# A change to a kernel

A Trainium2 kernel in raw Bass. Each change is traced through the code before it is run; then its result is given, and at the end why.

## The inputs

From the reference program:

~~~python
D_MODEL = 1024
BATCH = 1
SEQ = 256
DEPTH = 2
HEAD_DIM = 64
ROPE_THETA = 10000.0
NORM_EPS = 1e-6
Q_BLOCK = 128
NEG_INF = -1e30
NSA_Q_HEADS = 8
NSA_KV_HEADS = 2
NSA_GROUP = NSA_Q_HEADS // NSA_KV_HEADS
N_BRANCH = 3
CMP_LEN = 32
CMP_STRIDE = 16
CMP_HIDDEN = 256
SLC_LEN = 64
SLC_TOPN = 16
WIN_LEN = 512
FORCE_BONUS = 1e4
DIL_PAIRS = ((128, 1), (512, 4), (2048, 16))
DIL_N_GROUPS = len(DIL_PAIRS)
DIL_HEADS_PER_GROUP = 4
DIL_SLOT_HEADS = DIL_N_GROUPS * DIL_HEADS_PER_GROUP
DIL_MAX_WINDOW = max(w for w, _ in DIL_PAIRS)
SB_HEADS = D_MODEL // HEAD_DIM
D_FF = 2816
CONV_WIDTH = 3
NSA_Q_COLS = NSA_Q_HEADS * HEAD_DIM
NSA_KV_COLS = 2 * N_BRANCH * NSA_KV_HEADS * HEAD_DIM
NSA_GATE_COLS = NSA_Q_HEADS * N_BRANCH
DIL_COLS = 3 * DIL_SLOT_HEADS * HEAD_DIM
EVEN_IN = NSA_Q_COLS + NSA_KV_COLS + NSA_GATE_COLS + DIL_COLS
EVEN_OUT = NSA_Q_HEADS * HEAD_DIM + DIL_HEADS_PER_GROUP * HEAD_DIM
ODD_IN = 3 * SB_HEADS * HEAD_DIM
ODD_OUT = SB_HEADS * HEAD_DIM
def setup_inputs(seed: int = 0) -> dict:
    key = jax.random.key(seed)
    ks = jax.random.split(key, 13)
    n_even = (DEPTH + 1) // 2
    n_odd = DEPTH // 2
    f32 = jnp.float32
    def w(k, shape, fan_in):
        return jax.random.normal(k, shape, f32) * fan_in ** -0.5
    return {
        'x': jax.random.normal(ks[0], (BATCH, SEQ, D_MODEL), f32),
        'norm_g': 1.0 + 0.05 * jax.random.normal(ks[1], (DEPTH, 4, D_MODEL), f32),
        'even_w_in': w(ks[2], (n_even, D_MODEL, EVEN_IN), D_MODEL),
        'even_w_out': w(ks[3], (n_even, EVEN_OUT, D_MODEL), EVEN_OUT),
        'cmp_pe': 0.02 * jax.random.normal(ks[4], (n_even, 2, CMP_LEN, HEAD_DIM), f32),
        'cmp_w1': w(ks[5], (n_even, 2, CMP_LEN * HEAD_DIM, CMP_HIDDEN), CMP_LEN * HEAD_DIM),
        'cmp_w2': w(ks[6], (n_even, 2, CMP_HIDDEN, HEAD_DIM), CMP_HIDDEN),
        'odd_w_in': w(ks[7], (n_odd, D_MODEL, ODD_IN), D_MODEL),
        'odd_w_out': w(ks[8], (n_odd, ODD_OUT, D_MODEL), ODD_OUT),
        'ffn_w_up': w(ks[9], (DEPTH, D_MODEL, 2 * D_FF), D_MODEL),
        'ffn_conv_w': w(ks[10], (DEPTH, CONV_WIDTH, 2 * D_FF), CONV_WIDTH),
        'ffn_conv_b': 0.02 * jax.random.normal(ks[11], (DEPTH, 2 * D_FF), f32),
        'ffn_w_down': w(ks[12], (DEPTH, D_FF, D_MODEL), D_FF),
    }
def setup_inputs(seed=0):
    import zlib
    import numpy as np
    out = dict(_drawn_inputs(seed))
    spreads = {}
    factors = {}
    for name, (base, spread) in spreads.items():
        noise = np.random.default_rng([zlib.crc32(name.encode()), seed]).standard_normal(out[name].shape)
        drawn = base * np.exp(spread * noise) if base else spread * noise
        out[name] = jnp.asarray(drawn.astype(out[name].dtype))
    for name, factor in factors.items():
        out[name] = (out[name] * factor).astype(out[name].dtype)
    return out
~~~

## The kernel

This version passes the check below. Parts that the changes do not touch are left out, as marked.

~~~python
from contextlib import ExitStack
import numpy as np
import concourse.bass as bass
from concourse import mybir
F32 = mybir.dt.float32
F32R = mybir.dt.float32r
BF16 = mybir.dt.bfloat16
U32 = mybir.dt.uint32
ALU = mybir.AluOpType
ACT = mybir.ActivationFunctionType
AX = mybir.AxisListType
P = 128
SEQ = 256
TT = SEQ // P
D = 1024
KT = D // P
HD = 64
EPS = 1e-6
NEG = -1e30
NSA_HEADS = 8
# ... lines 21 to 25 left out
NC = (SEQ - CMP_LEN) // CMP_STRIDE + 1
CPAD = 32
NCP = 16
CM = P // NCP
# ... lines 30 to 34 left out
SLOTS = 4
# ... lines 36 to 40 left out
BLK = 512
UNIT = 4 * BLK
RING = 4
LOOK = 2
# ... lines 45 to 47 left out
EVEN_KT = (NSA_HEADS + SLOTS) * HD // P
STAGES = [("in0", 7 * 2 + 4), ("out0", 2 * EVEN_KT // 4), ("up0", UP_CHUNKS * 2), ("down0", 2 * FT // 4),
          ("in1", 6 * 2), ("out1", 2 * KT // 4), ("up1", UP_CHUNKS * 2), ("down1", 2 * FT // 4)]
FIRST_UNIT = {}
NUNITS = 0
for _name, _n in STAGES:
    FIRST_UNIT[_name] = NUNITS
    NUNITS += _n
TQ, TDQ, TDK, TSLC, TWIN = 0, 4, 10, 16, 17
RES = TT
V_KC, V_VC, V_SLC, V_WIN, V_DIL = 0, 128, 256, 384, 512
TABLES, LATE = 3, 6
def build(nc, x, weights, wgate, cmpw2, pe2, gpre, gpost, convw, rope, ropec, cmask, rows, masks, gcol, tri,
          out):
    ctx = ExitStack()
    with ctx:
# ... lines 64 to 70 left out
        xhi, xlo = xpair[:, :, 0, :], xpair[:, :, 1, :]
# ... lines 72 to 83 left out
        c_identf = top("c_identf", [P, P])
        c_identb = top("c_identb", [P, P], BF16)
# ... lines 86 to 99 left out
        qkT = sb("qkT", [P, 18, SEQ], F32, a)
        gates = sb("gates", [P, TT, NSA_HEADS * BRANCH], F32, a)
        kcT = sb("kcT", [P, 2, NCP], F32, a)
        vc = sb("vc", [P, CM, HD], F32, a)
        stat = sb("stat", [P, 4, 8], F32, a)
# ... lines 105 to 125 left out
        probs = sb("probs", [P, 3, 1024], F32, b)
        probsT = sb("probsT", [P, 3, 1024], F32, b)
# ... lines 128 to 132 left out
        b.close()
        a.close()
        hid_hi = sb("hid_hi", [P, FT, SEQ], F32R, a)
        hid_lo = sb("hid_lo", [P, FT, SEQ], F32R, a)
        conv = sb("conv", [P, 2, 4, SEQ], F32, a)
        act_g = sb("act_g", [P, 2, 2, SEQ], F32, a)
        hidf = sb("hidf", [P, 2, 2, SEQ], F32, a)
# ... lines 140 to 145 stand in the diff
            return ap.rearrange("p (r i) -> p i r", r=RES)
        SPLIT_ONCE = sum(1 for _, _, b1 in PIECES if b1 < 4)
        def piece_of(i):
            u, b0, b1 = PIECES[i]
            return u, slice(b0 * BLK, b1 * BLK), b1 == 4
        def pieces_until(i):
            return sum(1 for _, _, b1 in PIECES[:i + 1] if b1 < 4)
# ... lines 153 to 158 left out
        def row_half(t, c):
            return ROW_HALVES.index((t, c)) + 1
# ... lines 161 to 169 left out
        hi_done, lo_done, unit_used = sem("hi_done"), sem("lo_done"), sem("unit_used")
# ... lines 171 to 180 left out
        in_free_act = sem("in_free_act")
# ... lines 182 to 193 left out
        it_scores, it_max, it_exp, it_coef, it_scaled, it_turned, it_pT0, it_pT1, it_pv, ot_hi, ot_lo = (
            sem("it_" + s) for s in ("scores", "max", "exp", "coef", "scaled", "turned", "pT0", "pT1", "pv", "ot_hi",
                                     "ot_lo"))
        residue_rstd = sem("residue_rstd")
# ... lines 198 to 200 left out
        up_tok, up_staged, up_turned, up_copy, up_sum, up_ident, up_tap1, up_free, up_gelu, up_hf, up_hi, up_lo = (
            sem("up_" + s) for s in ("tok", "staged", "turned", "copy", "sum", "ident", "tap1", "free", "gelu", "hf", "hi", "lo"))
        EVEN_STEPS = [("unit", 0, 0), ("unit", 0, 1), ("gate",), ("unit", 1, 0), ("gateT",), ("x2T",), ("unit", 1, 1),
                      ("unit", 2, 0), ("cmp1", 0, 0), ("unit", 2, 1), ("turn", 1), ("cmp1", 0, 1),
                      ("unit", 3, 0), ("cmp1", 1, 0), ("turn", 2), ("unit", 3, 1), ("cmp1", 1, 1),
                      ("unit", 4, 0), ("turn", 3), ("hidT",), ("unit", 4, 1), ("cmp2",), ("unit", 5, 0),
                      ("turn", 4), ("kcT",), ("unit", 5, 1), ("cscore",), ("unit", 6, 0), ("turn", 5),
                      ("unit", 6, 1)]
        ODD_STEPS = [("unit", c, half) for c in range(6) for half in range(2)]
        ODD_TILE = {1: 0, 2: SB_HEADS // 2, 3: 4, 4: SB_HEADS // 2 + 4}
        EVEN_ACT = 3
        EVEN_ROT = 5
        ITEMS = [("dil", 2 * pair + e, t) for pair in range(SLOTS // 2) for t in reversed(range(TT)) for e in range(2)] + \
                [("nsa", i, t) for i in range(NSA_PER) for t in reversed(range(TT))]
        NI, ND = len(ITEMS), 2 * SLOTS
# ... lines 216 to 229 stand in the diff
        def wide_before(n):
            return sum(1 for m in range(n) if wide(m))
        def dil_groups(t):
            tok = slice(t * P, (t + 1) * P)
            widths = [(0, slice(0, SEQ)), (1, tok), (2, tok)] if t == 0 else [(1, tok), (2, tok), (0, slice(0, SEQ))]
            at, found = 0, []
            for g, keys in widths:
# ... lines 237 to 239 left out
        def ends(steps, first):
            u, found = first, {}
            for step in steps:
                if step[0] in ("unit", "cmp1"):
# ... lines 244 to 247 left out
        EVEN_END, ODD_END = ends(EVEN_STEPS, FIRST_UNIT["in0"]), ends(ODD_STEPS, FIRST_UNIT["in1"])
# ... lines 249 to 266 left out
        def exps_until(n):
            return sum(1 if kind == "dil" else 4 for kind, _, _ in ITEMS[:n + 1])
# ... lines 269 to 272 left out
        def _(sp):
# ... lines 274 to 282 left out
            for signal, dst, src in ((tables_in, mask_f, masks), (tables_in, c_rope[:], rope),
# ... lines 284 to 286 left out
                sp.dma_start(dst, src).then_inc(signal, 16)
            sp.wait_ge(pre_rstd, TT)
            half = P // RES
            for t in range(TT):
                for r in range(RES):
                    sp.dma_start(rstdr[t * half:(t + 1) * half, r:r + 1],
                                 rstd[r:P:RES, 0, t:t + 1]).then_inc(residue_rstd, 16)
# ... lines 294 to 308 left out
        def _(act):
# ... lines 310 to 314 left out
            def split(slot, at, wait_used):
                act.wait_ge(raw_in[slot], 16 * (at[1] - (1 if slot < HALVED else 0)))
                if wait_used:
                    act.wait_ge(unit_used, at[0] - (RING - 1))
                act.copy(whi[:, slot, :], raw[:, slot, :]).then_inc(hi_done, 1)
            def split_half(u, i):
                slot = u % RING
                if i == 0:
                    act.wait_ge(raw_in[slot], 16 * (u // RING + 1 - (1 if slot < HALVED else 0)))
                    act.wait_ge(unit_used, u - (RING - 1))
                act.copy(whi[:, slot, uhalf(i)], raw[:, slot, uhalf(i)]).then_inc(hi_done if i else first_hi, 1)
# ... lines 326 to 329 left out
            def split_piece(i):
                u, cols, done = piece_of(i)
                act.wait_ge(first_in[i], 16)
                act.copy(whi[:, u, cols], raw[:, u, cols]).then_inc(hi_done if done else first_hi, 1)
# ... lines 334 to 365 left out
            def pre_his(p, t):
                for c in range(2):
                    k0 = 0
                    if t == 0 and c == 0:
                        k0 = LEAD
                        act.wait_ge(lead_tr, p)
                        act.copy(xhi[:, 0:LEAD, 0:P], lead_rows(p)).then_inc(lead_hi, 1)
# ... lines 373 to 397 left out
            act.copy(wg_parts[:, :, 0:NSA_HEADS * BRANCH], c_wg[:]).then_inc(wg_done, 1)
# ... lines 399 to 402 left out
            row_squares(1, 1)
            load_gain(c_gpre, gpre, 1, gpre_in)
            load_gain(c_gpost, gpost, 0, gpost_in)
            def values_out(v0, bank, c0, c1, residue=False):
                for t in range(TT):
                    factor = rstdr[:, t:t + 1] if residue else rstd[:, 0, t:t + 1]
                    ins = act.activation(vbuf[:, t, v0:v0 + c1 - c0], ps[:, bank + t, c0:c1], ACT.Identity, scale=factor)
# ... lines 410 to 416 stand in the diff
                if kind == "dil":
                    act.activation(probs[:, s, 0:BLK], ps[:, n % 4, :], ACT.Exp, bias=stat[:, v, 0:1],
# ... lines 419 to 438 stand in the diff
                    if step not in (("unit", 0, 0), ("unit", 6, 1)):
                        split_ahead(u)
                    u += 1
                if step == ("unit", 6, 0):
                    split_ahead(u)
                    act.preload_act_table_set("exp_and_others")
                if step == ("unit", 0, 1):
                    act.wait_ge(unit_used, EVEN_END["unit", 0])
                    act.wait_ge(pre_rstd, TT)
                    for t in range(TT):
                        src = ps[:, t, 0:4 * HD].rearrange("p (k d) -> p k d", d=HD).unsqueeze(2)
                        act.activation(xn[:, 0, t * BLK:(t + 1) * BLK].rearrange("p (k e d) -> p k e d", e=2, d=HD),
                                       src.to_broadcast([P, 4, 2, HD]), ACT.Identity, scale=rstd[:, 0, t:t + 1])
                    values_out(V_SLC, 0, V_SLC, BLK)
                elif step == ("gate",):
                    act.wait_ge(gate_ready, 1)
                    act.copy(gatesT, ps[0:2 * CPAD, 7, 0:SEQ]).then_inc(gate_out, 1)
# ... lines 456 to 462 left out
                elif step == ("x2T",):
                    act.wait_ge(x2_turned, 1)
                    for par in range(2):
                        v = psh[par * HD:(par + 1) * HD, 12:16, :].rearrange("p k (m two) -> p k m two", two=2)
                        act.copy(x2[par * HD:(par + 1) * HD, :, :], v[:, :, :, par]).then_inc(x2_out, 1)
                elif step == ("unit", 1, 1):
                    act.wait_ge(xb_sum, 4)
                    act.wait_ge(xb_pad, 1)
                    act.copy(xb_parts[:, :, :, 0:2 * NC], xbf[:].rearrange("p a (k n) -> p a k n", k=CKT)).then_inc(xb_hid, 1)
                elif step[0] == "turn":
# ... lines 473 to 477 left out
                    if cuts[1]:
                        ins = act.copy(qkT[:, lo:lo + cuts[1], :].rearrange("p m (r i) -> p m r i", r=RES),
                                       psh[:, 8:8 + cuts[1], :].rearrange("p m (i r) -> p m r i", r=RES))
                    if cuts[1] < n:
                        ins = act.copy(qkT[:, lo + cuts[1]:lo + n, :], psh[:, 8 + cuts[1]:8 + n, :])
                    ins.then_inc(turned_out, 1)
                elif step == ("cmp1", 1, 1):
                    act.wait_ge(unit_used, EVEN_END["cmp1", 1])
                    act.copy(hid[:], ps[0:2 * CPAD, 6:8, 0:CMP_H]).then_inc(hid_out, 1)
                elif step == ("hidT",):
# ... lines 488 to 490 left out
                elif step == ("unit", 5, 1):
                    act.wait_ge(unit_used, EVEN_END["unit", 5])
                    act.wait_ge(rope_parts, TT * 5)
                    values_out(V_DIL, 2, 256, BLK)
                elif step == ("unit", 6, 1):
                    act.wait_ge(cs_step, 4)
# ... lines 497 to 518 stand in the diff
                pre(2 * layer + 1)
                act.wait_ge(late_in, 16 * LATE)
                act.preload_act_table_set("gelu_apprx_tanh_and_others")
                u0, k0 = FIRST_UNIT[f"up{layer}"], layer * UP_CHUNKS
                def identities(par, at, cofs):
                    b0 = up_bank(layer, par)
                    first = isinstance(at, int) and at == 0
                    if not first:
                        act.wait_ge(unit_used, u0 + 2 + 2 * at)
                        for bank in range(2):
                            act.copy(xn[:, par, bank * BLK:(bank + 1) * BLK].rearrange("p (m c) -> p m c", c=SEQ),
# ... lines 530 to 540 left out
                def hidden_hi(par, at, tile):
                    act.wait_ge(up_hf, 1 + k0 + 1 + at)
                    act.copy(hid_hi[:, tile, :], hidf[:, par]).then_inc(up_hi, 1)
                split_ahead(u0)
                act.wait_ge(up_tok, layer + 1)
                act.copy(xn[:, 0, 0:BLK], ps[:, UP_BANK[layer], :]).then_inc(up_staged, 1)
                act.wait_ge(unit_used, u0 + 2)
                for half in range(2):
                    cols = slice(half * SEQ, (half + 1) * SEQ)
                    act.copy(xn[:, 1, cols], ps[:, UP_BANK[layer] + 1, cols]).then_inc(up_staged, 1)
# ... lines 551 to 573 left out
            def sb_exp(n, hd):
                act.wait_ge(sb_absd, 2 * n + hd + 1)
                act.activation(sb_sp[:, n % 3, hd], sb_sp[:, n % 3, hd], ACT.Exp).then_inc(sb_exp1, 1)
# ... lines 577 to 579 left out
            def sb_weights(n, hd):
# ... lines 581 to 583 left out
                act.activation(sb_a[:, n % 2, hd], ps[:, sb_bank(n) + hd, 0:384], ACT.Exp).then_inc(sb_prob, 1)
            pre(2)
            u = FIRST_UNIT["in1"]
            for step in ODD_STEPS:
                if step[0] == "unit":
# ... lines 589 to 596 left out
                    if step[2] == 1:
# ... lines 598 to 603 left out
                        if c < 5:
                            act.wait_ge(unit_used, ODD_END["unit", c])
                        if c == 0:
                            act.copy(vbuf[:, :, 0:BLK], ps[:, 0:2, :]).then_inc(in_free_act, 1)
# ... lines 608 to 612 left out
            for n in range(NP):
# ... lines 614 to 618 left out
                if n == 0:
                    act.wait_ge(unit_used, ODD_END["unit", 5])
                    act.copy(vbuf[:, :, BLK:2 * BLK], ps[:, 6:8, :]).then_inc(in_free_act, 1)
# ... lines 622 to 629 left out
        def _(dve):
# ... lines 631 to 634 left out
            def split_half(u, i):
                slot = u % RING
                before = SPLIT_ONCE + u - (FIRST_UNIT["out0"] + LOOK)
                if i == 0:
                    dve.wait_ge(first_hi, before + 1)
                else:
                    dve.wait_ge(hi_done, u + 1)
                    dve.wait_ge(first_lo, before + 1)
                dve.tensor_tensor(wlo[:, slot, uhalf(i)], raw[:, slot, uhalf(i)], whi[:, slot, uhalf(i)].bitcast(F32),
                                  ALU.subtract).then_inc(lo_done if i else first_lo, 1)
# ... lines 645 to 652 left out
            def pre_gain(p):
                dve.wait_ge(gpre_in, 16 * p)
                dve.wait_ge(post_h, 2 * (p - 1) * TT + 1)
                dve.tensor_tensor(xn[:, 0, 0:BLK], h[:, 0, 0:BLK], c_gpre[:, 0:BLK], ALU.mult).then_inc(pre_hg, 1)
# ... lines 657 to 666 left out
            def pre_los(p, t):
                tok = slice(t * P, (t + 1) * P)
                for c in range(2):
# ... lines 670 to 676 left out
                    dve.tensor_tensor(xlo[:, 4 * c + k0:4 * c + 4, tok],
                                      ps[:, T_BANK[p] + 2 * t + c, k0 * P:].rearrange("p (k c) -> p k c", c=P),
                                      xhi[:, 4 * c + k0:4 * c + 4, tok].bitcast(F32), ALU.subtract).then_inc(pre_lo, 1)
            def post_gain(p, c, t):
                dve.wait_ge(post_sq, 4 * p + Y_ORDER[p].index((c, t)) + 1)
                dve.tensor_tensor(xn[:, t, colhalf(c)], ps[:, y_bank(p, t, c), :], c_gpost[:, colhalf(c)],
                                  ALU.mult).then_inc(post_yg, 1)
            def post_ms_of(p, t):
                dve.wait_ge(post_sq, 4 * p + Y_ORDER[p].index((1, t)) + 1)
# ... lines 686 to 723 left out
            def row_block_lo(k):
# ... lines 725 to 728 left out
                dve.scalar_tensor_tensor(xlo[:, k, 0:P], ps[:, ROW_BANK[k], 0:P], c_gcol[:, k:k + 1],
                                         xhi[:, k, 0:P].bitcast(F32), ALU.mult, ALU.subtract).then_inc(row_lo, 1)
# ... lines 731 to 736 left out
            def row_half_lo(t, c):
                dve.wait_ge(row_gain, row_half(t, c))
                dve.wait_ge(row_hi, ROW_K + row_half(t, c))
                tok = slice(t * P, (t + 1) * P)
                dve.tensor_tensor(xlo[:, 4 * c:4 * c + 4, tok], xn[:, t, colhalf(c)].rearrange("p (k c) -> p k c", c=P),
                                  xhi[:, 4 * c:4 * c + 4, tok].bitcast(F32), ALU.subtract).then_inc(row_lo, 1)
# ... lines 743 to 761 left out
            def rotate(c):
                bank = 2 * (c % 2)
                dve.wait_ge(unit_used, EVEN_END["unit", c])
# ... lines 765 to 767 left out
                for t in range(TT):
                    src = ps[:, bank + t, :].rearrange("p (h d) -> p h d", d=HD)
# ... lines 770 to 783 left out
            for step in EVEN_STEPS:
# ... lines 785 to 815 left out
                elif step == ("hidT",):
                    dve.wait_ge(hid_gelu, 1)
                    dve.wait_ge(vc_zero, 1)
                    for k in range(2):
                        src = hidT[:, 2 + k, :].rearrange("p (g n) -> p g n", g=2)
# ... lines 821 to 824 left out
                elif step == ("cmp2",):
# ... lines 826 to 828 left out
                    src = ps[0:2 * NC, 7, 0:HD]
# ... lines 830 to 839 left out
                elif step == ("kcT",):
                    dve.wait_ge(kc_turned, 1)
                    dve.wait_ge(kc_zero, 1)
                    for g in range(NSA_G):
                        rows = slice(g * HD, (g + 1) * HD)
                        ins = dve.tensor_copy(kcT[rows, g, 0:NC], ps[rows, 7, g * NC:(g + 1) * NC])
                    ins.then_inc(kc_out, 1)
                elif step == ("cscore",):
# ... lines 848 to 855 left out
                    dve.tensor_reduce(stc[:, 0, :], pcm[:, :, 0:NC], AX.X, ALU.max).then_inc(cs_step, 1)
# ... lines 857 to 860 left out
            def compressed_probs():
                dve.wait_ge(cs_exp, 1)
                dve.tensor_reduce(stc[:, 1, :], pcm[:, :, 0:NC], AX.X, ALU.add).then_inc(cs_step, 1)
# ... lines 864 to 866 left out
                for t in range(TT):
                    gv = gates[:, t, :].rearrange("p (g i b) -> p i g b", g=2, b=BRANCH)[:, :, :, 0]
                    o = slice(CM * t, CM * (t + 1))
# ... lines 870 to 872 left out
                dve.wait_ge(cs_step, 7)
                dve.tensor_tensor(pcm[:, :, 0:NC], pcm[:, :, 0:NC],
                                  stc[:, 2, :].unsqueeze(2).to_broadcast([P, TT * CM, NC]), ALU.mult).then_inc(cs_step, 1)
                dve.wait_ge(cs_step, 8)
                for t in range(TT):
                    o = slice(CM * t, CM * (t + 1))
                    ins = dve.tensor_tensor(pcm[:, o, 0:NC], pcm[:, o, 0:NC],
                                            c_cmask[:, 1, t, :].unsqueeze(1).to_broadcast([P, CM, NC]), ALU.mult)
# ... lines 881 to 893 stand in the diff
                k = 2 * BLK
                dve.wait_ge(it_turned, n + 1)
                if n >= 3:
                    dve.wait_ge(it_pv, n - 2)
                dve.tensor_copy(probsT[:, n % 3, BLK:k], ps[:, 5, 0:k - BLK]).then_inc(it_pT1, 1)
            def it_coefs(n):
                kind, j, t = ITEMS[n]
                v = n % 4
                dve.wait_ge(it_exp, exps_until(n))
                if kind == "dil":
                    dve.reciprocal(coef[:, v, 0:1], stat[:, v, 4:5]).then_inc(it_coef, 1)
                    return
                dve.reciprocal(coef[:, v, 0:4], stat[:, v, 4:8]).then_inc(it_coef, 1)
                dve.wait_ge(it_coef, coefs_until(n) - 1)
                gv = gates[:, t, :].rearrange("p (g i b) -> p g i b", g=2, b=BRANCH)[:, :, j, 1:3]
                dve.tensor_tensor(coef[:, v, 4:8].rearrange("p (g b) -> p g b", g=2),
                                  coef[:, v, 0:4].rearrange("p (g b) -> p g b", g=2), gv, ALU.mult).then_inc(it_coef, 1)
            def it_scale(n):
                kind, _, t = ITEMS[n]
                w, s, v = P * (t + 1), n % 3, n % 4
                dve.wait_ge(it_coef, coefs_until(n))
                if kind == "dil":
                    dve.tensor_scalar(probs[:, s, 0:BLK], probs[:, s, 0:BLK], coef[:, v, 0:1], None,
                                      ALU.mult).then_inc(it_scaled, 1)
                    return
                for m in range(4):
                    ins = dve.tensor_scalar(probs[:, s, m * w:(m + 1) * w], probs[:, s, m * w:(m + 1) * w],
                                            coef[:, v, 4 + m:5 + m], None, ALU.mult)
                ins.then_inc(it_scaled, 1)
            def tile_lo(tile):
# ... lines 924 to 960 stand in the diff
            plain_stage("out0", 2)
            junction(0)
            def ffn(layer):
                u0, k0 = FIRST_UNIT[f"up{layer}"], layer * UP_CHUNKS
                def sums(par, at):
                    for bank in range(2):
                        b0 = up_bank(layer, par) + 2 * bank
                        dve.wait_ge(up_copy, 2 * (at - 1) + (2 * layer * (UP_CHUNKS - 1) + bank + 1))
                        dve.tensor_tensor(ps[:, b0:b0 + 2, 0:SEQ], ps[:, b0:b0 + 2, 0:SEQ],
                                          xn[:, par, bank * BLK:(bank + 1) * BLK].rearrange("p (m c) -> p m c", c=SEQ),
# ... lines 971 to 1012 left out
            def sb_out(n):
                dve.wait_ge(sb_pv, n + 1)
                dve.tensor_copy(xhi[:, n, :], ps[:, 6 + n % 2, 0:SEQ]).then_inc(sb_ohi, 1)
# ... lines 1016 to 1054 left out
        def _(pool):
            pool.memset(c_mask[:, 0:2, :], 0.0).then_inc(warm_set, 1)
            pool.memset(mhalf[:], -0.5).then_inc(half_set, 1)
            pool.memset(c_identf[:], 0.0).then_inc(ident_zero, 1)
# ... lines 1059 to 1079 left out
            pool.wait_ge(unit_used, 2)
            pool.tensor_copy(c_mask[:], mask_f)
            pool.tensor_copy(c_identb[:], c_identf[:]).then_inc(mask_cast, 1)
# ... lines 1083 to 1136 left out
        def _(pe):
            def pre(p, t, halves=range(2)):
                for c in halves:
                    pe.wait_ge(pre_xn, normed_until(p, t) + c + 1)
                    for k in range(4 * c, 4 * c + 4):
# ... lines 1142 to 1145 left out
                        if t == 0 and k == 0:
                            ins.then_inc(unit_used, 1)
# ... lines 1148 to 1154 left out
            def tile_block(slot, b, kt, ohi, olo, t, out, start, stop):
                cols, tok = slice(b * BLK, (b + 1) * BLK), slice(t * P, (t + 1) * P)
# ... lines 1157 to 1167 left out
            def residue_unit(u):
# ... lines 1169 to 1172 left out
                ins.then_inc(unit_used, 1)
            def in_unit(u, bank, half, blocks=range(4)):
# ... lines 1175 to 1179 left out
                if blocks[-1] == 3:
                    ins.then_inc(unit_used, 1)
# ... lines 1182 to 1194 left out
            def channel_blocks(slot, at, b0, half):
# ... lines 1196 to 1201 left out
                ins.then_inc(unit_used, 1)
            def channel_unit(u, par, half):
                channel_blocks(u % RING, u, 4 * par, half)
            def first_units(u0, p, bank=0, tile_ready=None):
# ... lines 1206 to 1222 left out
                for t in range(TT):
# ... lines 1224 to 1235 left out
                    if t == TT - 1:
                        ins.then_inc(unit_used, 2)
# ... lines 1238 to 1250 left out
            def row_units():
# ... lines 1252 to 1295 left out
                ins.then_inc(unit_used, 2)
            def out_blocks(name, p, kts, ohi, olo, first, last, ready=None, tiles=range(TT)):
                u0 = FIRST_UNIT[name]
                for blk in range(first, last):
                    c, kt, u, b = blk // kts, blk % kts, u0 + blk // 4, blk % 4
                    if b == 0 or blk == first:
                        pe.wait_ge(lo_done, u + 1)
                    if ready is not None and c == 0:
                        ready(kt, tiles)
                    for t in tiles:
                        ins = tile_block(u % RING, b, kt, ohi, olo, t, ps[:, y_bank(p, t, c), :], kt == 0, kt == kts - 1)
                        if kt == kts - 1:
                            ins.then_inc(y_done[t], 1)
                        if blk == kts and b == 0 and t == 0:
                            ins.then_inc(unit_used, 1)
                    if b == 3 and tiles[-1] == TT - 1 and kt < kts - 1:
                        ins.then_inc(unit_used, 1)
# ... lines 1313 to 1324 left out
            def dil_qk(n):
                t = ITEMS[n][2]
                if n >= 4:
                    pe.wait_ge(it_exp, exps_until(n - 3))
                for g, keys, at in dil_groups(t):
                    for e in range(2):
                        hd = g * SLOTS + ITEMS[n + e][1]
                        rows = slice(HD * e, HD * e + HD)
                        pe.matmul(ps[:, n % 4 + e, at:at + keys.stop - keys.start],
                                  qkT[rows, TDQ + hd // 2, t * P:(t + 1) * P], qkT[rows, TDK + hd // 2, keys],
                                  start=at == 0, stop=False, skip_group_check=True)
                for e in range(2):
                    pe.matmul(ps[:, n % 4 + e, :], c_identb[:], c_mask[:, t:t + 2, :].rearrange("p m c -> p (m c)"),
# ... lines 1338 to 1367 stand in the diff
                pe.wait_ge(vc_zero, 2)
                for t in range(TT):
                    ins = pe.transpose(psq[:, 22 + t, :], pcm[:, CM * t:CM * (t + 1), :].rearrange("p m n -> p (m n)"),
                                       c_identf[:])
                ins.then_inc(pc_turned, 1)
            def tile_out(n, last):
                tile, t = TILE_OF[n], ITEMS[n][2]
# ... lines 1375 to 1383 stand in the diff
                for g, keys, at in dil_groups(t):
                    for kt in range(keys.start // P, keys.stop // P):
                        k = at // P + kt - keys.start // P
                        for e in range(2):
                            v0 = V_DIL + (g * SLOTS + ITEMS[n + e][1]) * HD
                            ins = pe.matmul(o[e * HD:(e + 1) * HD, :], vbuf[:, kt, v0:v0 + HD],
                                            probsT[:, (n + e) % 3, k * P:(k + 1) * P], start=k == 0,
                                            stop=k == BLK // P - 1, skip_group_check=True)
                ins.then_inc(it_pv, 2)
            def nsa_values(n):
# ... lines 1394 to 1400 stand in the diff
                        for g in range(NSA_G):
                            k, v0 = (2 * g + br) * (t + 1) + kt, (V_SLC, V_WIN)[br] + g * HD
                            ins = pe.matmul(o[g * HD:(g + 1) * HD, :], vbuf[:, kt, v0:v0 + HD],
                                            probsT[:, n % 3, k * P:(k + 1) * P], start=False,
                                            stop=br == 1 and kt == t, skip_group_check=True)
                ins.then_inc(it_pv, 1)
            u = FIRST_UNIT["in0"]
            for step in EVEN_STEPS:
                if step == ("unit", 6, 1):
                    pe.wait_ge(in_free_act, EVEN_ACT - 1)
                    dil_qk(0)
                if step[0] == "unit":
                    c, half = step[1:]
                    if c >= 2 and half == 0:
                        if c == 2:
                            pe.wait_ge(in_free_act, 1)
# ... lines 1417 to 1442 left out
                elif step == ("x2T",):
                    pe.wait_ge(in_free_act, 1)
                    pe.wait_ge(gate_out, 1)
                    for kg in range(4):
                        for t in range(TT):
                            src = xn[:, 0, t * BLK + kg * P:t * BLK + (kg + 1) * P]
# ... lines 1449 to 1462 left out
                elif step[0] == "cmp1":
                    kind, half = step[1:]
# ... lines 1465 to 1475 left out
                    ins.then_inc(unit_used, 1)
# ... lines 1477 to 1494 left out
                elif step == ("kcT",):
                    pe.wait_ge(kc_rot, 1)
                    pe.transpose(ps[:, 7, 0:2 * NC], kcr[:, 0:2, :].rearrange("p k d -> p (k d)"), c_identf[0:2 * NC, 0:2 * NC]).then_inc(kc_turned, 1)
# ... lines 1498 to 1507 left out
            def last_block(b):
                ins = residue_block((u - 1) % RING, b, 4 + b, False, b == 3)
                if b == 3:
                    ins.then_inc(unit_used, 1)
# ... lines 1512 to 1515 left out
            it_turn(0)
            dil_qk(2)
            last_block(2)
            it_turn(1)
            last_block(3)
            for n in range(2, ND, 2):
                if n + 2 < ND:
# ... lines 1523 to 1556 stand in the diff
            out_blocks("out0", 0, EVEN_KT, xhi, xlo, 7, 12, operand, (0,))
            out_blocks("out0", 0, EVEN_KT, xhi, xlo, 4, 12, operand, (1,))
            def ffn(layer):
                pre(2 * layer + 1, 0)
                u0, k0 = FIRST_UNIT[f"up{layer}"], layer * UP_CHUNKS
                def up_chunk(par, slots, at):
                    b0 = up_bank(layer, par)
# ... lines 1564 to 1566 left out
                for t in range(TT):
                    for m in range(4):
                        if t == 0 or m % 2 == 0:
                            pe.wait_ge(up_staged, (1 + TT) * layer + 1 + t + (m // 2 if t else 0))
                        ins = pe.transpose(ps[:, up_bank(layer, 0) + m, t * P:(t + 1) * P], xn[:, t, m * P:(m + 1) * P], c_identf[:])
# ... lines 1572 to 1584 left out
            def sb_scores(n):
# ... lines 1586 to 1588 left out
                for keys, toks in ((slice(0, P), slice(0, SEQ)), (slice(P, SEQ), slice(P, SEQ))):
                    for hd in range(2):
                        rows, c0 = slice(HD * hd, HD * hd + HD), keys.start + toks.start
                        pe.matmul(ps[:, sb_bank(n) + hd, c0:c0 + toks.stop - toks.start],
                                  qkT[rows, NP + n, keys], qkT[rows, n, toks], start=c0 == 0, stop=False,
                                  skip_group_check=True)
                for hd in range(2):
                    bank = sb_bank(n) + hd
                    ins = pe.matmul(psq[:, 4 * bank:4 * bank + 3:2, :], c_identb[:],
                                    c_mask[:, NG:NG + 1, 0:P].to_broadcast([P, 2, P]), start=False, stop=False,
                                    skip_group_check=True)
                ins.then_inc(sb_z, 1)
            def sb_sums(n):
                s = sb_bank(n)
                for hd in range(2):
                    pe.wait_ge(sb_spl, 2 * n + hd + 1)
                    for part in (sb_sphi, sb_splo):
                        pe.matmul(ps[:, s + hd, 0:384], tri_r[:, 0, :], part[:, n % 2, hd, :], start=False, stop=False,
                                  skip_group_check=True)
# ... lines 1608 to 1623 left out
            for step in ODD_STEPS:
                if step[0] == "unit":
# ... lines 1626 to 1629 left out
                    if c >= 2 and half == 0:
                        if c == 2:
                            pe.wait_ge(in_free_act, EVEN_ACT + 1)
# ... lines 1633 to 1644 left out
            for n in range(NP):
# ... lines 1646 to 1653 left out
                if n == 1:
                    pe.wait_ge(in_free_act, EVEN_ACT + 2)
# ... lines 1656 to 1664 left out
def lay_out(x, norm_g, even_w_in, even_w_out, cmp_pe, cmp_w1, cmp_w2, odd_w_in, odd_w_out, ffn_w_up, ffn_conv_w,
# ... lines 1666 to 1731 left out
    rows = np.concatenate([row // NCP == np.arange(CM)[None, :], pairsum], axis=1)
# ... lines 1733 to 1747 left out
~~~

## The check

Each version is built for the chip and then run in the instruction-level simulator with its race detector on. The run must end, and the outputs must be finite and agree with the reference within bounds. A version can fail by a data race, a semaphore race, a deadlock, NaN or inf, wrong values, a read of memory that it has not written, or a refusal by the build. The simulator fills memory that was never written with NaN and refuses most reads of bytes that still belong to an earlier tile.

## Change 1, to the kernel above

~~~diff
--- before.py
+++ after.py
@@ -140,6 +140,7 @@
         ps = ctx.enter_context(nc.psum_tensor("ps", [P, 8, BLK], F32))
         psq = ps[:, :, :].rearrange("p b (q c) -> p (b q) c", c=P)
         psh = ps[:, :, :].rearrange("p b (q c) -> p (b q) c", c=SEQ)
+        psbq = ps[:, :, :].rearrange("p b (q c) -> p b q c", c=P)
         def by_residue(ap):
             return ap.rearrange("p (i r) -> p r i", r=RES)
         def in_order(ap):
@@ -216,14 +217,15 @@
         NSA0 = SLOTS // 2
         NT = NSA0 + NSA_PER
         TILE_DONE = [4 * tile + 4 if tile < NSA0 else ND + 2 * (tile - NSA0) + 2 for tile in range(NT)]
-        TILE_OUT = {5: 0, 9: 1, 11: 2, 13: 3, 15: 4}
+        TILE_OUT = {4: 0, ND: 1, ND + 2: 2, ND + 4: 3}
         PC_TURN = 3
         SPLIT_AT = (14, 15, 16, 17)
         NP = SB_HEADS // 2
         def sb_bank(n):
             return 2 * ((n + 2) % 3)
-        def s_half(n):
-            return 4 * (n % 2)
+        def turn_bank(n):
+            kind, _, t = ITEMS[n]
+            return 7 if (kind == "dil" and n >= 3 and n % 2 == 1) or (kind == "nsa" and t == 0) else 4
         TILE_OF = [j // 2 if kind == "dil" else NSA0 + j for kind, j, _ in ITEMS]
         def wide(n):
             return ITEMS[n][0] == "nsa" and ITEMS[n][2] == TT - 1
@@ -410,7 +412,7 @@
                 ins.then_inc(in_free_act, 1)
             def it_probs(n):
                 kind, _, t = ITEMS[n]
-                s, w, o, v = n % 3, P * (t + 1), s_half(n), n % 4
+                s, w, v = n % 3, P * (t + 1), n % 4
                 act.wait_ge(it_max, n + 1)
                 if n >= 3:
                     act.wait_ge(it_turned, n - 2)
@@ -419,20 +421,21 @@
                                    accum_out=stat[:, v, 4:5]).then_inc(it_exp, 1)
                 else:
                     for m in range(4):
-                        act.activation(probs[:, s, m * w:(m + 1) * w], psh[:, o + m, 0:w], ACT.Exp,
+                        src = psh[:, m, :] if t else psbq[:, 2 + m // 2, m % 2, :]
+                        act.activation(probs[:, s, m * w:(m + 1) * w], src, ACT.Exp,
                                        bias=stat[:, v, m:m + 1], accum_out=stat[:, v, 4 + m:5 + m]).then_inc(it_exp, 1)
             def it_turned_out(n):
                 act.wait_ge(it_turned, n + 1)
                 if n >= 3:
                     act.wait_ge(it_pv, n - 2)
-                act.copy(probsT[:, n % 3, 0:BLK], ps[:, 4, :]).then_inc(it_pT0, 1)
+                act.copy(probsT[:, n % 3, 0:BLK], ps[:, turn_bank(n), :]).then_inc(it_pT0, 1)
             def tile_hi(tile):
                 act.wait_ge(it_pv, TILE_DONE[tile])
                 if tile < NSA0:
                     act.copy(xhi[:, tile, :].rearrange("p (i r) -> p i r", r=RES),
-                             in_order(ps[:, 6 + tile % 2, 0:SEQ])).then_inc(ot_hi, 1)
+                             in_order(ps[:, 6, 0:SEQ])).then_inc(ot_hi, 1)
                 else:
-                    act.copy(xhi[:, tile, :], ps[:, 6 + tile % 2, 0:SEQ]).then_inc(ot_hi, 1)
+                    act.copy(xhi[:, tile, :], ps[:, 6, 0:SEQ]).then_inc(ot_hi, 1)
             u = FIRST_UNIT["in0"]
             for step in EVEN_STEPS:
                 if step[0] in ("unit", "cmp1"):
@@ -497,22 +500,34 @@
                     act.activation(pcm[:, :, 0:NC], pcm[:, :, 0:NC], ACT.Exp).then_inc(cs_exp, 1)
                     it_probs(0)
                     it_probs(1)
-            for n in range(NI + 2):
-                if n == 2:
-                    act.wait_ge(unit_used, EVEN_END["unit", 6])
-                    act.wait_ge(residue_rstd, 16 * TT * RES)
-                    values_out(V_DIL + 256, 6, 0, BLK, True)
+            it_turned_out(0)
+            it_probs(2)
+            it_probs(3)
+            it_turned_out(1)
+            act.wait_ge(unit_used, EVEN_END["unit", 6])
+            act.wait_ge(residue_rstd, 16 * TT * RES)
+            values_out(V_DIL + 256, 6, 0, BLK, True)
+            for n in range(2, ND - 2, 2):
+                it_probs(n + 2)
+                it_probs(n + 3)
+                it_turned_out(n)
+                it_turned_out(n + 1)
+                if n in TILE_OUT:
+                    tile_hi(TILE_OUT[n])
+            for n in range(ND - 2, NI - 2, 2):
+                it_probs(n + 2)
+                it_probs(n + 3)
+                it_turned_out(n)
+                it_turned_out(n + 1)
+                if n in TILE_OUT:
+                    tile_hi(TILE_OUT[n])
+            for n in range(NI - 2, NI + 2):
                 if n < NI:
                     it_turned_out(n)
-                if n in TILE_OUT:
-                    tile_hi(TILE_OUT[n])
-                if n + 2 < NI:
-                    it_probs(n + 2)
-                if n == NI:
-                    tile_hi(NT - 1)
-                if n in SPLIT_AT:
-                    k = SPLIT_AT.index(n)
-                    split_half(FIRST_UNIT["out0"] + LOOK + k // 2, k % 2)
+                if n >= NI - 1 and n - (NI - 1) < 2:
+                    tile_hi(NT - 2 + n - (NI - 1))
+                k = SPLIT_AT.index(n)
+                split_half(FIRST_UNIT["out0"] + LOOK + k // 2, k % 2)
             plain_stage("out0", 2)
             post_squares(0, 0)
             def ffn(layer):
@@ -881,13 +896,15 @@
                 ins.then_inc(cs_step, 1)
             def it_maxima(n):
                 kind, _, t = ITEMS[n]
-                s, w, o = n % 4, P * (t + 1), s_half(n)
+                s = n % 4
                 dve.wait_ge(it_scores, n + 1)
                 if kind == "dil":
                     dve.tensor_reduce(stat[:, s, 0:1], ps[:, n % 4, :], AX.X, ALU.max, negate=True).then_inc(it_max, 1)
+                elif t:
+                    dve.tensor_reduce(stat[:, s, 0:4], psh[:, 0:4, :], AX.X, ALU.max, negate=True).then_inc(it_max, 1)
                 else:
-                    dve.tensor_reduce(stat[:, s, 0:4], psh[:, o:o + 4, 0:w], AX.X, ALU.max,
-                                      negate=True).then_inc(it_max, 1)
+                    dve.tensor_reduce(stat[:, s, 0:4].rearrange("p (g b) -> p g b", g=2), psbq[:, 2:4, 0:2, :], AX.X,
+                                      ALU.max, negate=True).then_inc(it_max, 1)
             def it_turned_out(n):
                 if not wide(n):
                     return
@@ -924,37 +941,38 @@
                 dve.wait_ge(ot_hi, tile + 1)
                 if tile < NSA0:
                     dve.tensor_tensor(xlo[:, tile, :].rearrange("p (i r) -> p i r", r=RES),
-                                      in_order(ps[:, 6 + tile % 2, 0:SEQ]),
+                                      in_order(ps[:, 6, 0:SEQ]),
                                       xhi[:, tile, :].bitcast(F32).rearrange("p (i r) -> p i r", r=RES),
                                       ALU.subtract).then_inc(ot_lo, 1)
                 else:
-                    dve.tensor_tensor(xlo[:, tile, :], ps[:, 6 + tile % 2, 0:SEQ], xhi[:, tile, :].bitcast(F32),
+                    dve.tensor_tensor(xlo[:, tile, :], ps[:, 6, 0:SEQ], xhi[:, tile, :].bitcast(F32),
                                       ALU.subtract).then_inc(ot_lo, 1)
             it_maxima(0)
             it_maxima(1)
             for n in range(2):
                 it_coefs(n)
                 it_scale(n)
-            for n in range(NI + 2):
-                if n == 2:
+            for n in range(0, NI - 2, 2):
+                it_maxima(n + 2)
+                it_maxima(n + 3)
+                it_turned_out(n)
+                for e in range(2):
+                    it_coefs(n + 2 + e)
+                    it_scale(n + 2 + e)
+                if n == 0:
                     compressed_probs()
-                if n + 2 < NI:
-                    it_maxima(n + 2)
-                if 1 <= n and n + 1 < NI:
-                    it_coefs(n + 1)
-                    it_scale(n + 1)
-                if n < NI:
-                    it_turned_out(n)
-                if n == PC_TURN:
+                if n == PC_TURN - 1:
                     dve.wait_ge(pc_turned, 1)
                     dve.tensor_copy(pcT[:], ps[:, 5, SEQ:2 * SEQ].rearrange("p (t c) -> p t c", t=TT)).then_inc(pc_out, 1)
                 if n in TILE_OUT:
                     tile_lo(TILE_OUT[n])
-                if n == NI:
-                    tile_lo(NT - 1)
-                if n in SPLIT_AT:
-                    k = SPLIT_AT.index(n)
-                    split_half(FIRST_UNIT["out0"] + LOOK + k // 2, k % 2)
+            for n in range(NI - 2, NI + 2):
+                if n < NI:
+                    it_turned_out(n)
+                if n >= NI - 1 and n - (NI - 1) < 2:
+                    tile_lo(NT - 2 + n - (NI - 1))
+                k = SPLIT_AT.index(n)
+                split_half(FIRST_UNIT["out0"] + LOOK + k // 2, k % 2)
             def plain_stage(name, ahead=0):
                 for u in range(FIRST_UNIT[name] + ahead, FIRST_UNIT[name] + dict(STAGES)[name]):
                     split_ahead(u)
@@ -1338,30 +1356,36 @@
                               start=False, stop=True, skip_group_check=True).then_inc(it_scores, 1)
             def nsa_qk(n):
                 _, j, t = ITEMS[n]
-                o, w = s_half(n), P * (t + 1)
+                w = P * (t + 1)
                 tok = slice(t * P, (t + 1) * P)
                 pe.wait_ge(it_exp, exps_until(n - 3 if n == ND else n - 2))
                 if n == ND:
                     pe.wait_ge(turned_out, 5)
+                def scores(g):
+                    return psh[:, 2 * g:2 * g + 2, :] if t else psbq[:, 2 + g, 0:2, :]
                 for g in range(NSA_G):
                     rows = slice(g * HD, (g + 1) * HD)
-                    pe.matmul(psh[:, o + 2 * g:o + 2 * g + 2, 0:w], qkT[rows, TQ + j, tok],
-                              qkT[rows, TSLC:TWIN + 1, 0:w], start=True, stop=False, skip_group_check=True)
+                    pe.matmul(scores(g), qkT[rows, TQ + j, tok], qkT[rows, TSLC:TWIN + 1, 0:w], start=True, stop=False,
+                              skip_group_check=True)
                 for g in range(NSA_G):
-                    ins = pe.matmul(psh[:, o + 2 * g:o + 2 * g + 2, w - P:w], c_identb[:],
+                    ins = pe.matmul(scores(g)[:, :, w - P:w], c_identb[:],
                                     c_mask[:, NG:NG + 1, P:SEQ].to_broadcast([P, 2, P]), start=False, stop=True,
                                     skip_group_check=True)
                 ins.then_inc(it_scores, 1)
             def it_turn(n):
                 pe.wait_ge(it_scaled, n + 1)
-                if n >= 1:
+                if 1 <= n <= 2:
                     pe.wait_ge(it_pT0, n)
+                elif n == 3:
+                    pe.wait_ge(in_free_act, EVEN_ACT)
+                elif n >= 4:
+                    pe.wait_ge(it_pT0, n - 1)
                 if wide(n) and wide_before(n):
                     pe.wait_ge(it_pT1, wide_before(n))
                 if n == ND:
                     pe.wait_ge(pc_out, 1)
                 for blk in range(blocks_of(n)):
-                    ins = pe.transpose(psq[:, 16 + blk, :], probs[:, n % 3, blk * P:(blk + 1) * P], c_identf[:])
+                    ins = pe.transpose(psq[:, 4 * turn_bank(n) + blk, :], probs[:, n % 3, blk * P:(blk + 1) * P], c_identf[:])
                 ins.then_inc(it_turned, 1)
             def compressed_turn():
                 pe.wait_ge(cs_step, 9)
@@ -1375,9 +1399,9 @@
                 pe.wait_ge(it_pT0, last + 1)
                 if wide_before(last + 1):
                     pe.wait_ge(it_pT1, wide_before(last + 1))
-                if t == TT - 1 and tile >= 2:
-                    pe.wait_ge(ot_lo, tile - 1)
-                return ps[:, 6 + tile % 2, t * P:(t + 1) * P]
+                if t == TT - 1 and tile >= 1:
+                    pe.wait_ge(ot_lo, tile)
+                return ps[:, 6, t * P:(t + 1) * P]
             def dil_values(n):
                 t = ITEMS[n][2]
                 o = tile_out(n, n + 1)
@@ -1394,7 +1418,7 @@
                 _, j, t = ITEMS[n]
                 o = tile_out(n, n)
                 if t == TT - 1:
-                    pe.matmul(ps[:, 6 + TILE_OF[n] % 2, 0:SEQ], vc[:, 2 * j:2 * j + 2, :].rearrange("p m d -> p (m d)"),
+                    pe.matmul(ps[:, 6, 0:SEQ], vc[:, 2 * j:2 * j + 2, :].rearrange("p m d -> p (m d)"),
                               pcT[:].rearrange("p t c -> p (t c)"), start=True, stop=False, skip_group_check=True)
                 for br in range(2):
                     for kt in range(t + 1):
@@ -1523,34 +1547,33 @@
                     dil_qk(n + 2)
                 else:
                     nsa_qk(ND)
+                    nsa_qk(ND + 1)
                 it_turn(n)
-                if n == 2:
-                    pe.wait_ge(in_free_act, EVEN_ACT)
-                dil_values(n - 2)
-                if n + 2 == ND:
-                    nsa_qk(ND + 1)
                 it_turn(n + 1)
                 if n + 1 == PC_TURN:
                     compressed_turn()
-            for n in range(ND, NI - 1):
-                if n + 2 < NI:
-                    nsa_qk(n + 2)
-                if n == NI - 2:
-                    nsa_values(n - 1)
+                dil_values(n - 2)
+            for n in range(ND, NI - 2, 2):
+                nsa_qk(n + 2)
+                nsa_qk(n + 3)
                 it_turn(n)
+                it_turn(n + 1)
                 if n == ND:
                     dil_values(ND - 2)
-                elif n < NI - 2:
+                else:
+                    nsa_values(n - 2)
                     nsa_values(n - 1)
+            it_turn(NI - 2)
+            nsa_values(NI - 4)
+            nsa_values(NI - 3)
+            it_turn(NI - 1)
             def operand(kt, tiles):
                 pe.wait_ge(ot_lo, kt + 1)
             pe.wait_ge(it_exp, exps_until(NI - 1))
-            out_blocks("out0", 0, EVEN_KT, xhi, xlo, 0, 1, operand)
-            it_turn(NI - 1)
+            out_blocks("out0", 0, EVEN_KT, xhi, xlo, 0, 2, operand)
             nsa_values(NI - 2)
-            out_blocks("out0", 0, EVEN_KT, xhi, xlo, 1, 3, operand)
             nsa_values(NI - 1)
-            out_blocks("out0", 0, EVEN_KT, xhi, xlo, 3, 4, operand)
+            out_blocks("out0", 0, EVEN_KT, xhi, xlo, 2, 4, operand)
             out_blocks("out0", 0, EVEN_KT, xhi, xlo, 4, 5, operand, (0,))
             out_blocks("out0", 0, EVEN_KT, xhi, xlo, 6, 7, operand, (0,))
             out_blocks("out0", 0, EVEN_KT, xhi, xlo, 5, 6, operand, (0,))
~~~

### Trace

1. The hunks in order.
 - `psbq`: a [P, bank, 4, 128] view of PSUM.
 - `TILE_OUT` is now {4:0, 8:1, 10:2, 12:3}. `s_half` gives way to `turn_bank`, which returns bank 4 or 7.
 - ACT `it_probs`: NSA scores come from banks 0,1 (t=1) or banks 2,3 (t=0). `it_turned_out` reads `turn_bank(n)`. `tile_hi` reads bank 6 only.
 - The ACT loop is regrouped in pairs, with a tail for n=14..17.
 - DVE `it_maxima` and `tile_lo` follow the new banks. Its loop is paired, and `compressed_probs` and the pcT copy move.
 - PE `nsa_qk`: new banks. `it_turn`: new `it_pT0` waits, and an `in_free_act` wait at n=3. `tile_out`: bank 6 with `ot_lo >= tile`.
 - PE order: values trail turns by a pair, and the out0 blocks are regrouped 0-2, then 2-4.

2. Constants. ND=8, NI=16, NSA0=2 and NT=6. Items 0,1 and 4,5 are dilated t=1, and items 2,3 and 6,7 are dilated t=0. From 8 on, even items are NSA t=1 (wide) and odd items are t=0. `TILE_DONE` = 4, 8, 10, 12, 14, 16. The tail calls `tile_hi(NT - 2 + n - (NI - 1))`, which is tile 4 at n=15 and tile 5 at n=16. Tiles 0 to 5 are each handled once and in order on ACT and DVE.

3. Score shapes. For t=0, `scores(g)` is `psbq[:, 2 + g, 0:2, :]`, [P,2,128], against a right side [64,2,128]. For t=1 it is `psh[:, 2g:2g+2, :]`, one full bank, against [64,2,256]. Each g owns a bank, so a `start=True` for g=1 clears no bits of g=0, and the two row halves do not share a bank. The PSUM page of the Trainium skill says a first matmul clears the whole bank over its quadrants; here that is harmless. ACT reads `psbq[:, 2 + m // 2, m % 2, :]`, so m = 2g+br, which matches `k = (2*g+br)*(t+1)+kt`. The DVE maximum reduces [P,2,2,128] into [P,2,2] in the same order. Only written halves are read.

4. Are score banks overwritten early? `dil_qk(4)` writes banks 0,1 after it_exp >= 2, and `dil_qk(6)` writes banks 2,3 after 4. `nsa_qk(8)` writes banks 0,1 after `exps_until(5)`=6, so items 4,5 are done. `nsa_qk(9)` writes banks 2,3 after `exps_until(7)`=8, so items 6,7 are done. `nsa_qk(10)` waits 12 (item 8, same banks) and `nsa_qk(11)` waits 16 (item 9). The DVE maximum precedes each exp through it_max. Closed.

5. Turn banks. Items 0,1,2 use bank 4, item 3 uses 7, item 4 uses 4, item 5 uses 7, 6 uses 4, 7 uses 7, 8 uses 4 and 5, 9 uses 7, and so on. Turns 1 and 2 wait it_pT0 >= n. From n=4 the wait is `it_pT0 >= n - 1`, so item n-2, the last user of that bank, is copied out. Turn 3 skips it_pT0; its bank 7 was last read by `values_out(V_DIL + 256, 6, 0, BLK, True)`, closed by `pe.wait_ge(in_free_act, EVEN_ACT)`. Bank 5 at turn 8 is guarded by pc_out, and at 10, 12 and 14 by it_pT1 >= 1, 2, 3.

6. Bank 6. The first write is `dil_values(0)`, after turn 3's in_free_act wait in PE order, so unit 6 has been evacuated. Tile 1 begins at `dil_values(4)` with ot_lo >= 1, tile 2 at `nsa_values(8)` with 2, tile 3 with 3, tile 4 with 4 and tile 5 with 5. The t=0 dilated half restarts with start=True, which clears bits but not the finished t=1 columns. The NSA vc matmul opens all 256 columns, and both halves then accumulate with no other start in bank 6 between them.

7. Opening progress. `it_turn(0)` needs it_scaled 1, from the DVE prologue. `dil_qk(2)` follows. ACT copies item 0, so turn 1 (it_pT0 >= 1) runs. `it_probs(2)` needs it_max 3, which DVE gives at n=0. `it_probs(3)` needs it_turned 1. ACT then copies item 1 and waits for unit 6, which PE finishes in `last_block(3)` without needing more from ACT here. Are vbuf rows ready for `dil_values(0)`? The third in_free_act follows that copy.

8. Loop n=2. PE: `dil_qk(4)`, then turn 2 (scaled 3, pT0 2), turn 3 (scaled 4), the compressed turn, `dil_values(0)`. DVE: maxima 4,5, then coefs 5 needs it_exp 6. ACT `it_probs(5)` needs it_turned 3, given by turn 2. DVE then waits pc_turned; PE reaches it with cs_step 9 from `compressed_probs()`, already run at DVE n=0. ACT `it_turned_out(3)` needs it_pv 1, from `dil_values(0)`. No cycle.

9. Loops n=4 and 6. Turn 5 needs it_pT0 4, given. `dil_values(2)` needs 4 and raises it_pv to 4. ACT `it_turned_out(5)` needs it_pv 3, then `tile_hi(0)` needs 4. At n=6, `nsa_qk(9)` stands ahead of turn 6 and needs it_exp 8: `it_probs(7)` needs only it_turned 5, from turn 4. Turn 7 needs it_pT0 6, from `it_turned_out(5)`. `dil_values(4)` needs ot_lo 1, and DVE gives it at the end of its n=4. ACT `it_turned_out(7)` needs it_pv 5, which `dil_values(4)` supplies.

10. Middle NSA trip, n=10. PE: qk 12 needs it_exp 20 and qk 13 needs 24; `it_probs(11)` needs it_turned 9, given. Turn 10 needs it_pT0 9 and it_pT1 1; turn 11 needs it_pT0 10, where `it_turned_out(9)` needed it_pv 7 from `dil_values(6)`, issued at PE n=8. `nsa_values(8)` needs ot_lo 2, from DVE n=8. ACT `it_turned_out(11)` needs it_pv 9, raised by `nsa_values(8)`; `tile_hi(2)` needs 10, from `nsa_values(9)`. No cycle.

11. Tail. Turn 14 needs pT0 13 and pT1 3. `nsa_values(12)` needs ot_lo 4 (DVE n=12), and `nsa_values(13)` needs pT0 14. Turn 15 needs pT0 14. ACT n=15 needs it_pv 13 to copy and 14 for tile 4. Out blocks 0,1 need ot_lo 1 and 2 and their unit's lo_done. `nsa_values(14)` needs ot_lo 5, from DVE n=15, before `nsa_values(15)` and tile 5. The split halves keep their order 14, 15, 16, 17 and wait on in0 units only, as far as unit_used goes.

12. SBUF slots. `probs` slot n%3 is refilled after it_turned >= n-2, and `probsT` after it_pv >= n-2 on ACT and DVE alike. `stat` and `coef` use n%4: `it_maxima(n+3)` reuses the slot of n-1, whose coefs and scale ran in the previous DVE trip. Its exp preceded those coefs.

13. Out0 banks. The definition of `y_bank` is left out. The wait `it_exp >= exps_until(NI - 1)` before block 0 clears banks 0 to 3. Had block 6 used bank 6, it would now meet tile 5's late reads, because block 6 runs before the kt=5 operand wait. Nothing printed puts it there. Block 3 still closes its unit with `b == 3`, so the unit_used counts stand.

14. Weighing. No fault follows from the printed lines. The riskiest new access is turn 3 in bank 7 without an it_pT0 wait, closed by the in_free_act wait; next is the single output bank, closed by `pe.wait_ge(ot_lo, tile)`. The hidden `y_bank` leaves some doubt. The forecast is that the version passes.

Verdict before the run: it passes the check (chance of passing: 88 in 100).

### Result

The version passed the check.

## Why change 1 passed

A near version failed with a data race:

~~~text
PsumBankConflict: PSUM bank conflict (core 0): PE WRITE(ps) and the earlier Activation READ(ps) both use PSUM bank 6, partitions 0-31, and nothing orders them: the earlier instruction is Activation instruction #76 and engine PE is only synchronized with Activation instructions through #75.
Prior Instruction I-310 : ACT TensorCopy wait:S[it_pv]>=4 out=[dt.float32r@xpair_set:[[4096, 128], [1, 256]]] in=[dt.float32@ps_set+3072:[[4096, 128], [1, 128], [128, 2]]]  update:S[it_ot_hi]++1
[cut]
~~~

From that version to this one (the hunks that bear on the fault; 6 others are left out):

~~~diff
--- before.py
+++ after.py
@@ -224,11 +224,7 @@
         def sb_bank(n):
             return 2 * ((n + 2) % 3)
-        def late_half(j):
-            return 2 * (j % 2)
         def turn_bank(n):
             kind, _, t = ITEMS[n]
             return 7 if (kind == "dil" and n >= 3 and n % 2 == 1) or (kind == "nsa" and t == 0) else 4
-        def tile_half(tile):
-            return slice(SEQ * (tile % 2), SEQ * (tile % 2) + SEQ)
         TILE_OF = [j // 2 if kind == "dil" else NSA0 + j for kind, j, _ in ITEMS]
         def wide(n):
@@ -438,7 +434,7 @@
                 if tile < NSA0:
                     act.copy(xhi[:, tile, :].rearrange("p (i r) -> p i r", r=RES),
-                             in_order(ps[:, 6, tile_half(tile)])).then_inc(ot_hi, 1)
+                             in_order(ps[:, 6, 0:SEQ])).then_inc(ot_hi, 1)
                 else:
-                    act.copy(xhi[:, tile, :], ps[:, 6, tile_half(tile)]).then_inc(ot_hi, 1)
+                    act.copy(xhi[:, tile, :], ps[:, 6, 0:SEQ]).then_inc(ot_hi, 1)
             u = FIRST_UNIT["in0"]
             for step in EVEN_STEPS:
@@ -947,9 +942,9 @@
                 if tile < NSA0:
                     dve.tensor_tensor(xlo[:, tile, :].rearrange("p (i r) -> p i r", r=RES),
-                                      in_order(ps[:, 6, tile_half(tile)]),
+                                      in_order(ps[:, 6, 0:SEQ]),
                                       xhi[:, tile, :].bitcast(F32).rearrange("p (i r) -> p i r", r=RES),
                                       ALU.subtract).then_inc(ot_lo, 1)
                 else:
-                    dve.tensor_tensor(xlo[:, tile, :], ps[:, 6, tile_half(tile)], xhi[:, tile, :].bitcast(F32),
+                    dve.tensor_tensor(xlo[:, tile, :], ps[:, 6, 0:SEQ], xhi[:, tile, :].bitcast(F32),
                                       ALU.subtract).then_inc(ot_lo, 1)
             it_maxima(0)
@@ -1407,7 +1400,7 @@
                 if wide_before(last + 1):
                     pe.wait_ge(it_pT1, wide_before(last + 1))
-                if t == TT - 1 and tile >= 2:
-                    pe.wait_ge(ot_lo, tile - 1)
-                return ps[:, 6, tile_half(tile)][:, t * P:(t + 1) * P]
+                if t == TT - 1 and tile >= 1:
+                    pe.wait_ge(ot_lo, tile)
+                return ps[:, 6, t * P:(t + 1) * P]
             def dil_values(n):
                 t = ITEMS[n][2]
@@ -1426,5 +1419,5 @@
                 o = tile_out(n, n)
                 if t == TT - 1:
-                    pe.matmul(ps[:, 6, tile_half(TILE_OF[n])], vc[:, 2 * j:2 * j + 2, :].rearrange("p m d -> p (m d)"),
+                    pe.matmul(ps[:, 6, 0:SEQ], vc[:, 2 * j:2 * j + 2, :].rearrange("p m d -> p (m d)"),
                               pcT[:].rearrange("p t c -> p (t c)"), start=True, stop=False, skip_group_check=True)
                 for br in range(2):
~~~

The place most easily broken is bank 6, which now holds every output tile in the same 256 columns. PE starts tile 1 in `dil_values(4)` while ACT and DVE may still be reading tile 0. The line that orders this is `pe.wait_ge(ot_lo, tile)` under `tile >= 1`. `tile_lo` itself waits `ot_hi >= tile + 1`, so ot_lo covers both readers.

The near version alternated halves of bank 6 with `tile_half` and waited only `ot_lo >= tile - 1` from tile 2. Tile 1 therefore had no wait on tile 0's readers. The message names the ACT copy with `wait:S[it_pv]>=4`, input `ps_set+3072` and update `it_ot_hi`. That is `tile_hi(0)`, reading the first half of bank 6. The PE instruction is not named; it is likely the first matmul of `dil_values(4)` into the other half.

The rule is that disjoint columns do not separate two engines: bank and quadrant do. The message gives it as bank 6, partitions 0-31, and the Trainium skill's PSUM page reports the same for the chip. The near version was not run on a chip.

The trace in hindsight. The forecast was right. Step 6 decided it: tile 1 waits `ot_lo` >= 1 and each later tile its own number. One step is false.

Step 12: the coefs and scale of item n-1 "ran in the previous DVE trip". Trip m runs `it_coefs` for m+2 and m+3, so item n-1 belongs to trip n-4, two trips earlier. The order it argues still holds, with more margin.

Step 13 rested on the left-out `y_bank`; the pass settles that doubt for the simulator only. Step 14 put turn 3 in bank 7 ahead of the single output bank, while the near run shows the latter as the place that broke.

To carry over. When output tiles are packed into one PSUM bank, check that the writer of each tile waits for both readers of the previous one, even where the columns are disjoint, because the conflict is per bank and quadrant.
